# A change to a kernel

A Trainium2 kernel in raw Bass. Each change is traced through the code before it is run; then its result is given, and at the end why.

## The inputs

From the reference program:

~~~python
D_MODEL = 1024
BATCH = 1
SEQ = 512
DEPTH = 2
N_MIXERS = 2
N_A_LAYERS = (DEPTH + 1) // 2
N_B_LAYERS = DEPTH // 2
GDN_HEADS = 8
GDN_DK = 128
GDN_DV = 128
GDN_CONV = 4
GDN_CHUNK = 64
GDN_HK = GDN_HEADS * GDN_DK
GDN_HV = GDN_HEADS * GDN_DV
GDN_IN = 2 * GDN_HK + 2 * GDN_HV + 2 * GDN_HEADS
GDN_CONV_CH = 2 * GDN_HK + GDN_HV
DSW_GROUPS = ((128, 1), (512, 4), (2048, 16))
DSW_N_GROUPS = len(DSW_GROUPS)
DSW_HEADS = 8
DSW_DH = 64
DSW_HG = DSW_HEADS * DSW_DH
DSW_IN = 3 * DSW_N_GROUPS * DSW_HG
REL_BUCKETS = 32
REL_MAX_DIST = 2048
REL_HEADS = DSW_N_GROUPS * DSW_HEADS
FFN_HIDDEN = -(-8 * D_MODEL // (3 * 256)) * 256
RMS_EPS = 1e-6
HEAD_DIM = 64
ROPE_THETA = 10000.0
NORM_EPS = 1e-6
NEG = -1e30
BRANCH_W = D_MODEL // 2
N_BRANCH = 4
NSA_HEADS = BRANCH_W // HEAD_DIM
NSA_KV = 2
NSA_R = NSA_HEADS // NSA_KV
CMP_LEN = 32
CMP_STRIDE = 16
CMP_HIDDEN = 256
SEL_LEN = 64
SEL_TOPK = 16
NSA_WINDOW = 512
SEL_Q_CHUNK = 32
FORCE_BONUS = 1e3
SWA_KV = 2
Q_BLOCK = 128
def setup_inputs(seed=0):
    out = dict(first_inputs(seed))
    for name, value in second_inputs(seed + 1).items():
        if name != "x":
            out[name + "_2"] = value
    return out
def setup_inputs(seed=0):
    import zlib
    import numpy as np
    out = dict(_drawn_inputs(seed))
    spreads = {}
    factors = {'norm_mix': 2.973,
     'gdn_out_norm': 4.472,
     'dsw_q_norm': 27.738,
     'dsw_k_norm': 21.986,
     'swa_sinks_2': 200.0,
     'conv_b_2': 200.0,
     'conv_ln_b_2': 200.0,
     'ffn_conv_b_2': 69.671,
     'norm_ffn': 6.61,
     'rel_bias': 3.225,
     'norm_mix_pre_2': 4.893,
     'norm_mix_post_2': 28.946,
     'norm_ffn_pre_2': 13.969,
     'norm_ffn_post_2': 28.574,
     'nsa_cmp_pos_2': 60.165,
     'conv_ln_g_2': 64.0,
     'pool_scale_2': 11.294,
     'nsa_cmp_w1_2': 2.726}
    for name, (base, spread) in spreads.items():
        noise = np.random.default_rng([zlib.crc32(name.encode()), seed]).standard_normal(out[name].shape)
        drawn = base * np.exp(spread * noise) if base else spread * noise
        out[name] = jnp.asarray(drawn.astype(out[name].dtype))
    for name, factor in factors.items():
        out[name] = (out[name] * factor).astype(out[name].dtype)
    return out
~~~

## The kernel

This version passes the check below. Parts that the changes do not touch are left out, as marked.

~~~python
import math
from contextlib import ExitStack, contextmanager
import numpy as np
import concourse.bass as bass
from concourse import mybir
from concourse.alu_op_type import AluOpType as ALU
F32 = mybir.dt.float32
ACT = mybir.ActivationFunctionType
LOG_AND_EXP, GELU, SILU = 6, 11, 18
NEG_TOP = -3.0e38
AX = mybir.AxisListType
ds = bass.ds
P = 128
S = 512
D = 1024
KT = D // P
TT = S // P
# ... lines 18 to 20 left out
GH, GDK, GCONV, GC = 8, 128, 4, 128
BETA_ROWS = slice(32, 40)
GHK = GH * GDK
GCH = 3 * GHK
NCH = S // GC
LEVELS = 7
HC = GC // 2
WG, WH, WD = 3, 8, 64
# ... lines 29 to 48 left out
def constant_tables():
    p = np.arange(P)
    row, col = p[:, None], p[None, :]
# ... lines 52 to 56 left out
    near, far = row % HC, col[:, :HC]
# ... lines 58 to 110 left out
class Core:
    def __init__(self, nc, ctx, ins, out):
        self.nc, self.ins, self.out = nc, ins, out
        self.turn = 0
        self.ada_loaded = [ctx.enter_context(nc.semaphore(f"ada_loaded{i}")) for i in range(7)]
        self.vecs_late, self.rows_loaded = [ctx.enter_context(nc.semaphore(n)) for n in ("late_vectors_loaded", "decay_weights_loaded")]
        self.first_head = [ctx.enter_context(nc.semaphore(f"first_head_weights{i}")) for i in range(2)]
        self.x_kept = ctx.enter_context(nc.semaphore("residual_kept"))
        self.kept = nc.dram_tensor("residual", (P, KT, S), F32, kind="Internal").ap()
# ... lines 120 to 125 left out
        self.vec = sb("vectors", [P, 8 * P])
        self.mod = sb("modulation", [P, DEPTH * 48])
        self.cond = sb("cond", [P, KT])
        self.quarters_added = sb("quarters_added", [P, 32])
        self.gains = sb("modulated_gains", [P, DEPTH * 2 * KT])
        self.ident = sb("ident", [P, P])
        self.ones = sb("ones", [P, P])
        self.halves = sb("halves", [P, P])
# ... lines 134 to 137 left out
        self.ps = ctx.enter_context(nc.psum_tensor("psum", [P, 8, 512], F32))
# ... lines 139 to 141 left out
    def const(self, name, rows=P):
        w = TABLES[name].shape[1]
        return self.ins["constants"][0:rows, PLACES[name]:PLACES[name] + w]
    def column(self, name, n=0):
        return self.places[name] + n
# ... lines 147 to 149 left out
        bank, used = self.banks[self.turn], self.banks[1 - self.turn]
# ... lines 151 to 160 left out
def stream_weights(sp, c, steps, loads, loaded, done, first=0, ahead=0):
# ... lines 162 to 184 left out
def columns(w, n0, n):
    return w.rearrange("(k p) n -> p k n", p=P)[:, :, ds(n0, n)]
def set_up(c, ring, vec_rows, w_ab, scalars):
    nc, ins = c.nc, c.ins
    rows = []
    def vectors(name, ap, half=None):
# ... lines 191 to 205 left out
    loads, at = [], 0
    for name, ap, _ in rows:
# ... lines 208 to 210 left out
        for part, c0, w in parts:
            done = 0
            while done < n:
                r = at + done
                k = min(n - done, P - r % P)
                loads.append((r // P, r % P, k, c0, w, part[done:done + k, :]))
                done += k
# ... lines 218 to 225 stand in the diff
        x_loaded = sems[10:10 + TT]
        ada = Modulation(c, sems[14:19])
        cond_turned, selected, diagonal_ready, ones_loaded, inverted = sems[19:24]
        diagonal, row, cond_rows = c.h[:, 0, :], c.h[:, 1, :], c.slots[0][0:KT, 2 * D:2 * D + P]
        @block.gpsimd
        def _(pool):
            nc.gpsimd.memset(vec_rows[:, 7, :], 0.0).then_inc(cleared, 1)
            nc.gpsimd.memset(c.eps[:, :], EPS).then_inc(cleared, 1)
            nc.gpsimd.memset(w_ab[:, :, :], 0.0).then_inc(cleared, 1)
        @block.sync
        def _(sp):
            sp.dma_start(cond_rows[:, :], ins["c"].rearrange("a (k p) -> (a k) p", p=P)).then_inc(cond_loaded, 16)
# ... lines 238 to 252 stand in the diff
            nc.tensor.transpose(c.ps[:, 7, 0:KT], cond_rows[:, :], c.ident[0:KT, 0:KT]).then_inc(cond_turned, 1)
            for batch in range(2):
                for t in range(TT):
                    pe.wait_ge(x_loaded[t], 16)
                    for k in range(4 * batch, 4 * batch + 4):
                        if k == KT - 1:
                            pe.wait_ge(copied, 1)
                        last = nc.tensor.transpose(c.ps[:, k % (KT - 1), t * P:(t + 1) * P],
                                                   x_rows[:, t, k * P:(k + 1) * P], c.ident[:, :])
                        if t == TT - 1:
# ... lines 263 to 287 stand in the diff
            for t in range(TT):
                act.wait_ge(x_loaded[t], 16)
# ... lines 290 to 307 stand in the diff
            dve.wait_ge(cond_loaded, 32)
            ada.space(dve)
            nc.vector.tensor_reduce(c.quarters_added[:, :], c.ident[:, :].rearrange("p (q n) -> p n q", q=4), AX.X, ALU.add
                                    ).then_inc(selected, 1)
            for k in range(KT):
                dve.wait_ge(turned, k + 1)
                nc.vector.tensor_copy(c.x[:, k, :], c.ps[:, k % (KT - 1), :]).then_inc(copied, 1)
            dve.wait_ge(rooted, 1)
# ... lines 316 to 333 stand in the diff
    def __init__(self, c, sems, rows=5, columns=7):
        self.c, self.rows, self.columns = c, rows, columns
        self.spaced, self.multiplied, self.kept, self.turned, self.biased = sems
# ... lines 337 to 345 left out
    def load(self, engine, ring, n, half):
        ks = slice(half * (KT // 2), (half + 1) * (KT // 2))
        engine.dma_start(ring[self.place(n)][:, ks, :], columns(self.c.ins["w_ada"][0, :, :], n * 512, 512)[:, ks, :]
                         ).then_inc(self.c.ada_loaded[self.place(n)], 16)
    def multiply(self, pe, i, n, tile):
        c, nc = self.c, self.c.nc
        for k in range(KT):
            part = self.WIDE * (k % 4)
            last = nc.tensor.matmul(c.ps[part:part + self.WIDE, self.rows, :], self.standing[:, k, self.CENTRE - i:self.CENTRE - i + self.WIDE],
                                    tile[:, k, :], start=(i == 0 and k < 4), stop=(i == n - 1 and k >= KT - 4))
        last.then_inc(self.multiplied, 1)
    def keep(self, dve, n, row):
        dve.wait_ge(self.multiplied, n)
        self.c.nc.vector.tensor_copy(row, self.c.ps[:, self.rows, :]).then_inc(self.kept, 1)
    def turn(self, pe, n, row):
        c, nc = self.c, self.c.nc
        pe.wait_ge(self.kept, 1)
# ... lines 363 to 368 stand in the diff
        c.nc.vector.tensor_tensor(c.mod[:, 4 * first:4 * (first + n)], c.ps[:, self.columns, 0:4 * n],
                                  c.vec[:, b + 4 * first:b + 4 * (first + n)], ALU.add).then_inc(self.biased, 1)
        dve.wait_ge(self.biased, 1)
def modulated_gain(c, layer, half):
    g = c.column(("norm_mix", "norm_ffn")[half], layer * KT)
    m = layer * 48 + (1, 4)[half] * KT
    o = (layer * 2 + half) * KT
    return c.nc.vector.scalar_tensor_tensor(c.gains[:, o:o + KT], c.mod[:, m:m + KT], 1.0, c.vec[:, g:g + KT], ALU.add, ALU.mult)
def modulation(c, layer, part):
    return layer * 48 + part * KT
class Norm:
    def __init__(self, c, sems, diagonal, gain, shift=None, bank=0):
        self.c, self.diagonal, self.gain, self.shift, self.bank = c, diagonal, gain, shift, bank
        self.diagonal_ready, self.spread, self.scaled, self.ready = sems
    def scalar(self, act):
        c, nc = self.c, self.c.nc
        if self.shift is not None:
            for k in range(KT):
                act.wait_ge(self.scaled, k + 1)
                nc.scalar.activation(c.h[:, k, :], c.h[:, k, :], ACT.Identity, bias=self.shift(k)).then_inc(self.ready, 1)
    def tensor(self, pe):
        c, nc = self.c, self.c.nc
# ... lines 391 to 402 stand in the diff
CORE_BUSY = 6
def put_diagonal(c, to, column):
    return c.nc.vector.tensor_tensor(to.rearrange("p (t n) -> p t n", t=TT), c.ident[:, :].unsqueeze(1).to_broadcast([P, TT, P]),
                                     column[:, :].unsqueeze(2).to_broadcast([P, TT, P]), ALU.mult)
class RowStats:
    LAST = KT - 2
    def __init__(self, c, sems, square, total, bank):
        self.c, self.square, self.total, self.bank = c, square, total, bank
        self.squared, self.summed, self.spread, self.rooted = sems
    def square_tile(self, act, n, s, ap):
        act.wait_ge(self.summed, n + 1)
        self.c.nc.scalar.activation(self.square[:, s, :], ap, ACT.Square).then_inc(self.squared, 1)
    def parts(self, pe):
        pe.wait_ge(self.summed, self.LAST + 2)
        yield self.total[:, :]
        for s in range(2):
            pe.wait_ge(self.squared, self.LAST + s + 1)
# ... lines 420 to 422 left out
        for j, part in enumerate(self.parts(pe)):
# ... lines 424 to 433 left out
    def root(self, act):
        c, of = self.c, self.c.ps[:, self.bank, :]
        act.wait_ge(self.spread, 1)
        c.nc.scalar.activation(of, of, ACT.Ln, bias=c.eps[:, :], scale=1.0 / D).then_inc(self.rooted, 1)
        act.wait_ge(self.rooted, 1)
        c.nc.scalar.activation(of, of, ACT.Exp, scale=-0.5).then_inc(self.rooted, 1)
# ... lines 440 to 446 left out
def modulated(c, layer, half):
    gain, shift = (layer * 2 + half) * KT, modulation(c, layer, 3 * half)
    return lambda k: c.gains[:, gain + k:gain + k + 1], lambda k: c.mod[:, shift + k:shift + k + 1]
class ProjectOut:
    def __init__(self, c, load, kt, moving, loaded, done, freed, **before):
        self.c, self.load, self.kt, self.moving = c, load, kt, moving
        self.loaded, self.done, self.freed, self.before = loaded, done, freed, before
# ... lines 454 to 457 left out
    def sync(self, sp, ahead=0):
# ... lines 459 to 463 left out
    def vector(self, dve, finish, stats):
        def tile(n, s):
            dve.wait_ge(self.done, n + (self.first + 3))
            finish(n, self.c.ps[:, 4 * s, :]).then_inc(self.freed, 1)
        stats.begin(dve)
        with dve.Fori(0, stats.LAST // 2) as i:
            for s in range(2):
                tile(i * 2 + s, s)
                stats.add_tile(dve, i * 2 + s, s)
        for s in range(2):
            tile(stats.LAST + s, s)
# ... lines 475 to 484 left out
class SevenProducts:
# ... lines 486 to 489 left out
    HALF = S // 2
    KH = FT // 2
# ... lines 492 to 498 left out
        self.before = 0
        self.folded, self.half_done, self.done, self.combined, self.t_in, self.t_hidden, self.multiplied, self.link = sems[2:10]
    def block(self, slot, b, kc=4):
        return slot[:, b * 512:b * 512 + kc * P]
    def operand(self, hidden, name, k):
        at = {"b11": 0, "b21": 0, "b22": 1, "t3": 1}
        if name in at:
            far = name in ("b21", "b22")
            of = self.hidden if hidden else self.c.h
# ... lines 508 to 512 left out
    def sync(self, sp, load_in, load_out, ahead=False):
# ... lines 514 to 561 left out
    def whole_products(self, pe, q, s, g, ks, ready=None):
        c, nc, at = self.c, self.c.nc, slice(q * self.HALF, (q + 1) * self.HALF)
# ... lines 564 to 605 left out
        late = whole or lead
        ORDER = ((self.P1, self.A11, "b11"), (self.P2, self.A12, "b21"), (self.P6, self.S2, "t2"), (self.P7, self.S3, "t3"),
                 (self.P4, self.A22, "t4"), (self.P5, self.S1, "t1"), (self.P3, self.S4, "b22"))
        def products(s, bank, hidden, k0, kc, begin, end, folds, first=False):
# ... lines 610 to 656 left out
        to, a, b = ((t1, b12, b11), (t2, b22, t1), (b12, b22, b12), (t4, b21, t2))[n]
# ... lines 658 to 679 left out
        near, far = self.hidden[:, ds(i, 1), :], self.hidden[:, ds(i + self.KH, 1), :]
# ... lines 681 to 694 left out
        near, far = slice(0, self.HALF), slice(self.HALF, S)
# ... lines 696 to 720 left out
def first_ffn_weights(c, sp, layer, steps=range(2)):
# ... lines 722 to 725 left out
class LayerAhead:
# ... lines 727 to 733 left out
        self.rows = sb("bias_rows_here", [WH, 4, 256])
# ... lines 735 to 769 left out
    def scale_rows(self, dve, q, u, part):
        c, nc = self.c, self.c.nc
        to = self.scaled[:, ds(q, 1), :]
        if part == 0:
            dve.wait_ge(self.half_loaded[u], q * 16 + 16)
        for at in (2 * part, 2 * part + 1):
            k = 4 * u + at
            row, col = self.tile[:, u, at:at + 1, :], c.cond[:, k:k + 1]
# ... lines 778 to 793 left out
    def add_bias(self, dve):
        c, nc, n = self.c, self.c.nc, 4 * ADA_FIRST
        at, b = 4 * ADA_TILES * self.layer, c.column("b_ada") + 4 * ADA_TILES * self.layer
        dve.wait_ge(self.summed, 1)
        nc.vector.tensor_tensor(c.mod[:, at:at + n], c.ps[:, 2, 0:n], c.vec[:, b:b + n], ALU.add).then_inc(self.biased, 1)
        dve.wait_ge(self.biased, 1)
        modulated_gain(c, self.layer, 0)
def swiglu(c, layer, ahead=None):
    nc = c.nc
    w_in, w_out = c.ins["w_ffn_in"][layer, :, :], c.ins["w_ffn_out"][layer, :, :]
    with c.nc.sbuf_tensor(f"ffn_hidden{layer}", [P, FT, S], F32) as hidden:
        with c.stage(gate=[P, 2, S], up=[P, 2, S], total=[P, S], square=[P, 2, S], sums_in=[P, 3, KT // 2, S // 2],
# ... lines 806 to 811 left out
            norm = Norm(c, sems[12:16], None, *modulated(c, layer, 1), bank=FFN_BANK)
# ... lines 813 to 929 left out
def pair_weights(c, engine, n, pair, loaded):
    for g in range(2):
        engine.dma_start(SevenProducts.tile_in(c, pair, g),
                         columns(c.ins["gdn_w_in"][0, :, :], n * P + (2 * pair + g) * GHK, P)).then_inc(loaded, 16)
class DecayRows:
    G, E, B = range(3)
    AB, COLS, VECS = 4, 4, (7, 6)
    def __init__(self, c, sems, st, ring, vec_rows, decay_rows, decay_cols, w_ab, scalars):
        self.c, self.ring, self.vec_rows = c, ring, vec_rows
        self.decay_rows, self.decay_cols, self.w_ab, self.scalars = decay_rows, decay_cols, w_ab, scalars
# ... lines 940 to 961 stand in the diff
    def modulate(self, pe, i):
        n = ADA_FIRST + i
        at = Modulation.place(n)
        pe.wait_ge(self.c.ada_loaded[at], 64 if at == ADA_AGAIN else 32)
        self.ada.multiply(pe, i, ADA_ROWS, self.ring[at])
    def turn(self, pe):
        c, nc = self.c, self.c.nc
        self.ada.turn(pe, ADA_ROWS, self.row)
        pe.wait_ge(self.rows_stacked, 4)
        for t in range(TT):
            last = nc.tensor.transpose(c.ps[:, self.COLS, t * P:(t + 1) * P], self.stacked[:, t * P:(t + 1) * P], c.ident[:, :])
        last.then_inc(self.turned, 1)
    def scalar(self, act):
        c, nc, G, E, B = self.c, self.c.nc, self.G, self.E, self.B
        work, stacked, decay_rows, scalars = self.work, self.stacked, self.decay_rows, self.scalars
        link = Links(act, self.links[0])
        self.norm.scalar(act)
        act.wait_ge(c.rows_loaded, 80)
        link.do(nc.scalar.activation(scalars[:, 2:3], scalars[:, 0:1], ACT.Exp))
        nc.scalar.activation(scalars[:, 3:4], scalars[:, 2:3], ACT.Copy, scale=-1.0).then_inc(self.rate_ready, 1)
# ... lines 982 to 986 left out
        nc.scalar.activation(decay_rows[0:GH, E, :], decay_rows[0:GH, G, :], ACT.Exp).then_inc(self.e_ready, 1)
        act.wait_ge(self.rest_ready, 1)
        act.wait_ge(self.cleared, 1)
# ... lines 990 to 1001 left out
    def sum_rows(self, dve, consts, loaded):
        nc, G = self.c.nc, self.G
        work, decay_rows, scalars = self.work, self.decay_rows, self.scalars
# ... lines 1005 to 1020 left out
    def keep_vectors(self, dve):
        c, nc = self.c, self.c.nc
        dve.wait_ge(self.late_turned, 1)
        dve.wait_ge(self.projected, 1)
        nc.vector.tensor_copy(c.vec[:, 2 * P:4 * P], c.ps[:, self.VECS[0], 2 * P:4 * P])
        nc.vector.tensor_copy(c.vec[:, 4 * P:8 * P], c.ps[:, self.VECS[1], :])
# ... lines 1027 to 1032 left out
class HeadProducts(SevenProducts):
# ... lines 1034 to 1045 left out
        nc, b, at = self.c.nc, lambda j: self.block(self.c.slots[pair], j), n * 8 + 4 * pair
# ... lines 1047 to 1061 left out
    def multiply(self, pe, n, pair, which, first=False):
        c, nc, at = self.c, self.c.nc, n * 8 + 4 * pair
# ... lines 1064 to 1093 left out
        nc, p, at, step = self.c.nc, self.product, n * 8 + 4 * pair, n * 2 + pair
# ... lines 1095 to 1105 left out
    def combine_late(self, dve, n, pair, c1, c2):
        nc, p, at, step = self.c.nc, self.product, n * 8 + 4 * pair, n * 2 + pair
        u2, u3, u4 = (self.work[:, j, :] for j in range(3))
        far = slice(self.HALF, S)
        dve.wait_ge(self.done, step + 1)
        nc.vector.tensor_tensor(u4, u2, p(self.P5), ALU.add).then_inc(self.link, 1)
        self.put(c2, far, u3, p(self.P5))
        dve.wait_ge(self.link, at + 4)
        self.put(c1, far, u4, p(self.P3))
def gdn_heads(c, st, ring, vec_rows, decay_rows, decay_cols, w_ab, scalars):
    nc = c.nc
# ... lines 1117 to 1123 stand in the diff
        kb = root[:, 1, :]
        (consts, freed, filtered, convolved, silued, squared, summed, rooted, normed,
         picked, spread, kb_ready, exponent, decayed, products, k_turned, v_turned, q_decayed, dve_link,
# ... lines 1127 to 1129 left out
        LINKS, TAPS_LINKS = 1, 3 * (GCONV - 2)
        raw = [st[name][:, GH - 1, :] for name in ("qk", "lt", "kd")]
        def z(n):
# ... lines 1133 to 1145 stand in the diff
        @block.gpsimd
        def _(pool):
            nc.gpsimd.memset(rows.stacked, 0.0).then_inc(rows.cleared, 1)
            seven.gpsimd(pool)
        @block.tensor
        def _(pe):
            def head(n, s, follow):
# ... lines 1153 to 1159 left out
                pe.wait_ge(squared, n * 2 + 2)
# ... lines 1161 to 1192 left out
                for t in range(TT):
                    at = slice(t * P, (t + 1) * P)
                    last = nc.tensor.matmul(c.ps[:, 4, at], qkv[:, 1, at], kb[:, at], start=True, stop=True)
                last.then_inc(products, 1)
            rows.project(pe)
            seven.multiply(pe, 0, 0, (P1, P2, P6, P7, P4), first=True)
# ... lines 1199 to 1204 stand in the diff
            rows.modulate(pe, 3)
            rows.turn(pe)
            seven.multiply(pe, 0, 1, (P5, P3), first=True)
# ... lines 1208 to 1214 left out
        def _(act):
# ... lines 1216 to 1218 left out
            def filter_tile(n, s, t):
# ... lines 1220 to 1222 left out
                nc.scalar.activation(two_qkv[:, s, t, :], raw[t], ACT.Copy,
                                     scale=c.vec[:, ds(n + (cw + 3 * 24 + t * GH), 1)]).then_inc(filtered, 1)
# ... lines 1225 to 1227 left out
            def begin(n, s):
                filter_tile(n, s, 0)
                filter_tile(n, s, 1)
                for at in (slice(0, GH), BETA_ROWS):
                    nc.scalar.activation(picks[at, s, :], c.ones[at, :], ACT.Copy, scale=hot[at, ds(n, 1)]).then_inc(picked, 1)
# ... lines 1233 to 1267 left out
        def _(dve):
# ... lines 1269 to 1285 left out
            def head(n, s, follow):
# ... lines 1287 to 1325 left out
                flat = decay.rearrange("p t n -> p (t n)")
                nc.vector.tensor_tensor(st["qk"][:, ds(n, 1), :], c.ps[:, 7, :], flat, ALU.mult)
                made = c.ps[:, 4, :].rearrange("p (t n) -> p t n", t=TT)
# ... lines 1329 to 1335 stand in the diff
            seven.sum_input(dve, 1, rows.norm.ready)
            dve.wait_ge(rows.projected, 1)
            seven.sum_input(dve, 2, rows.norm.ready)
# ... lines 1339 to 1347 stand in the diff
            seven.combine_early(dve, 0, 1, raw[2], z(0))
            seven.combine_late(dve, 0, 1, raw[2], z(0))
            with dve.Fori(0, GH // 2 - 1) as i:
# ... lines 1351 to 1354 left out
class CoreOut(SevenProducts):
# ... lines 1356 to 1360 left out
    def load(self, sp, pair):
        for g in range(2):
            sp.dma_start(self.tile_in(self.c, pair % 2, g), columns(self.c.ins["gdn_w_out"][0, :, :], (2 * pair + 1 - g) * P, P)
                         ).then_inc(self.loaded[pair % 2], 16)
    def operand(self, hidden, name, k):
        at = {"b11": 0, "b21": 0, "b22": 1, "t3": 1}
# ... lines 1367 to 1370 left out
        nc, b, at = self.c.nc, lambda j: self.block(self.c.slots[pair % 2], j), 4 * pair
# ... lines 1372 to 1382 left out
    def multiply(self, pe, pair, which):
# ... lines 1384 to 1418 left out
    def combine(self, dve, pair, finish, early):
        nc, at, p = self.c.nc, 4 * pair, lambda r: self.product(pair, r)
        u2, u3, u4, u1 = (self.work[:, j, :] for j in range(4))
        c1, c2 = (self.tiles[:, 2 * (pair % 2) + j, :] for j in range(2))
        near, far = slice(0, self.HALF), slice(self.HALF, S)
# ... lines 1424 to 1444 left out
    def vector(self, dve, finish, stats):
        stats.begin(dve)
        for pair in range(self.PAIRS):
            self.combine(dve, pair, finish, True)
            if pair:
                for s in range(2):
                    stats.add_tile(dve, 2 * pair - 2 + s, s)
            self.combine(dve, pair, finish, False)
# ... lines 1453 to 1458 left out
def gdn_core(c, layer, st, tu, uu):
    nc = c.nc
    HALF = GH // 2
    nw, og = st["lt"], st["qd"]
    with c.stage(levels=[P, LEVELS, HC], masked=[P, 2, S], pairs=[P, 2, S], inner=[P, 2, S], scaled=[P, ADA_LATE, S],
# ... lines 1464 to 1515 left out
        def _(pool):
# ... lines 1517 to 1541 left out
            for k in range(KT):
                half, at = k // (KT // 2), k % (KT // 2)
                row, col = tile[:, half, at, :], c.cond[:, k:k + 1]
# ... lines 1545 to 1561 left out
            def turn(h):
                pe.wait_ge(started, h + 1)
                if h >= 2:
                    pe.wait_ge(t_begun, h)
                first, bank = pair_of[h % 4], 4 if h == 1 else 6
                for at in CHUNKS:
                    for b in BLOCKS:
                        nc.tensor.matmul(c.ps[b, bank, at], first[b, at], c.ident[b, b], start=True, stop=True)
                    for b, other in CROSSED:
                        last = nc.tensor.matmul(c.ps[other, bank + 1, at], c.ident[b, b], first[b, at],
                                                start=True, stop=True)
                last.then_inc(turned, 1)
# ... lines 1574 to 1867 left out
def gated_deltanet(c, layer):
    nc = c.nc
    with ExitStack() as ctx:
        sb = lambda name, shape: ctx.enter_context(nc.sbuf_tensor(name, shape, F32))
        st = {"z": sb("silu_z", [P, GH, S]), "qd": sb("q_decayed", [P, GH, S]), "qk": sb("qk_decayed", [P, GH, S]),
              "lt": sb("l_transposed", [P, GH, S]), "kbg": sb("keys_beta_decay", [P, GH, S]),
              "kd": sb("keys_to_end", [P, GH, S]), "vb": sb("values_beta", [P, GH, S]),
              "ends": sb("decay_of_chunks", [P, GH, NCH])}
        ring = [st[name][:, :, :] for name in ("z", "qd", "qk", "lt", "kbg", "kd", "vb")]
        with (nc.sbuf_tensor("decay_rows", [BETA_ROWS.stop, 3, S], F32) as rows, nc.sbuf_tensor("decay_cols", [P, TT, 4 * GH], F32) as cols,
              nc.sbuf_tensor("vector_rows", [P, 8, P], F32) as vec_rows, nc.sbuf_tensor("decay_scalars", [GH, 4], F32) as scalars):
# ... lines 1879 to 1905 left out
        at = 4 * max(g - 1, 0)
# ... lines 1907 to 1913 left out
        nc, b, at = self.c.nc, lambda j: self.block(self.c.slots[m % 2], j), 4 * (m - 1)
# ... lines 1915 to 1919 left out
        nc, b, at = self.c.nc, lambda j: self.block(self.c.slots[m % 2], j), 4 * (m - 1)
# ... lines 1921 to 1924 left out
        bank, half = self.PLACE[r]
# ... lines 1926 to 1929 left out
        far, half = name in ("b21", "b22"), name == "b22"
        return self.h_of[m // (WH // 2)][:, k + far * (KT // 2), half * self.HALF:(half + 1) * self.HALF]
    def multiply(self, pe, m, which):
        c, nc, at, g = self.c, self.c.nc, 4 * (m - 1), m // (WH // 2)
# ... lines 1934 to 1955 left out
        nc, p, at = self.c.nc, self.product, 4 * (m - 1)
# ... lines 1957 to 1966 left out
        nc, p, at = self.c.nc, self.product, 4 * (m - 1)
# ... lines 1968 to 1977 left out
    for part in (1, 0, 2):
# ... lines 1979 to 1982 left out
def window_attention(c, layer, scratch, biases, o_groups, neg_max, sums, tile):
    nc = c.nc
    NP = WH // 2
    NM, NR = WG * NP, WG * NP * TT
    with c.stage(square=[P, 2, S], root=[P, 2, 8], key_root=[P, S], q_two=[P, 2, S], k_two=[P, 2, S], v_rows=[P, 2, TT, P],
# ... lines 1988 to 1996 left out
        norm = Norm(c, sems[32:36], None, *modulated(c, layer, 0), bank=NORM_BANK)
# ... lines 1998 to 2003 left out
        Q, K, V, SUMS, SCORES, TURNED, OUT = 0, 1, 2, 3, 4, 6, 7
        column = lambda of, r: of[:, :].rearrange("p (g n a b) -> p g n a b", g=WG, n=NP, a=2)[:, r // 16, r // TT % NP, :, r % TT]
# ... lines 2006 to 2149 left out
            def turn(r):
                b, first, nk = keys(r)
                pe.wait_ge(exped, 2 * r + 2)
                if r:
                    pe.wait_ge(turned_copied, r)
                for j in range(2 * nk):
                    a = j // nk
                    last = nc.tensor.transpose(c.ps[:, TURNED, j * P:(j + 1) * P],
                                               probs[:, r % 2, a, (j % nk) * P:(j % nk + 1) * P], c.ident[:, :])
                last.then_inc(turned, 1)
# ... lines 2160 to 2201 left out
            def keep(m, part):
                if m in (0, LAST):
                    act.wait_ge(projected, 2 * (m == LAST) + part + 1)
                    of = c.ps[:, (K, Q)[part], :]
                else:
                    act.wait_ge(seven.combined, 4 * m)
                    of = qk_raw[:, 1 - part, :]
                if m:
                    act.wait_ge(summed, 2 * m - 1 + part)
                nc.scalar.activation(square[:, part, :], of, ACT.Square).then_inc(squared, 1)
                if m >= 2:
                    act.wait_ge(scored, TT * (m - 1))
                nc.scalar.activation((k_two, q_two)[part][:, m % 2, :], of, ACT.Copy).then_inc(kept, 1)
# ... lines 2215 to 2361 left out
        (consts, masked, ordered, dve_link, differed, exped, weighed, widened, spread, scaled, added, pool_added, next_cleared, x_back) = sems[:14]
# ... lines 2363 to 2465 left out
        at = SLOT - (n // 2 + 1) * self.kt * P
# ... lines 2467 to 2488 left out
def dilated_attention(c, layer, ahead, scratch):
    nc = c.nc
    with ExitStack() as ctx:
# ... lines 2492 to 2494 left out
        with nc.sbuf_tensor("biases", [P, WH, 4, P], F32) as biases:
# ... lines 2496 to 2500 left out
    at = c.column(name)
# ... lines 2502 to 2511 left out
WIDE = {QA0: Q_A, QA1: Q_A + P, QD0: Q_D, QD1: Q_D + P}
# ... lines 2513 to 2527 left out
    sems = c.next_sems()
    for s, tile in enumerate(compressed_weights(c)):
        sp.wait_ge(done, FT + 3 * SevenProducts.PAIRS + 1 + s)
        for half in range(2):
# ... lines 2532 to 2552 left out
        nc, b, at = self.c.nc, lambda j: self.block(self.c.slots[slot], j), 4 * q
# ... lines 2554 to 2558 left out
        nc, b, at = self.c.nc, lambda j: self.block(self.c.slots[slot], j), 4 * q
# ... lines 2560 to 2567 left out
        far, half = name in ("b21", "b22"), name == "b22"
        return self.c.h[:, k + far * (KT // 2), half * self.HALF:(half + 1) * self.HALF]
    def multiply(self, pe, q, slot, far_free):
        c, nc, at = self.c, self.c.nc, 4 * q
# ... lines 2572 to 2591 left out
        nc, p, at = self.c.nc, self.product, 4 * q
        u2, u3, u4 = (self.work[:, j, :] for j in range(3))
        c1, c2, near, far = self.raw[:, t, :], self.raw[:, t + 1, :], slice(0, self.HALF), slice(self.HALF, S)
# ... lines 2595 to 2632 left out
        at = br * 8 + g * 4
# ... lines 2634 to 2653 left out
        norm = Norm(c, sems[39:43], None, layer_gain(c, "norm_mix_pre_2", layer), bank=NORM_BANK)
# ... lines 2655 to 2659 left out
        after = c.next_sems()
# ... lines 2661 to 2668 left out
            def load(g, j):
                sp.wait_ge(projected, g * 4 + (j + 1))
                attend_step(c, sp, layer, g, j, STEPS[j], HALVES, WIDE, loaded[j % 2])
# ... lines 2672 to 2910 left out
            def const(dst, src):
                act.dma_start(dst, src).then_inc(consts, 16)
# ... lines 2913 to 3131 left out
        of = ((t1, b12, b11), (t2, b22, t1), (t3, b22, b12), (t4, b21, t2))
        if n in (1, 3):
            dve.wait_ge(self.t_in, (n + 1) // 2)
        to, a, b = of[n]
# ... lines 3136 to 3180 left out
def conv_pool_gates(c, layer, o_conv, o_pool, gates, sums_in, early):
    nc, w_in, w_gate = c.nc, c.ins["w_in_2"], c.ins["w_gate_2"]
    CT = BW // P
# ... lines 3184 to 3383 left out
    def __init__(self, c, sems, out, gain, square, total, diagonal, next_norm=True):
        self.next_norm = next_norm
        self.c, self.out, self.gain, self.square, self.total, self.diagonal = c, out, gain, square, total, diagonal
# ... lines 3387 to 3429 left out
        late = self.late_tiles()
# ... lines 3431 to 3468 left out
    def vector(self, dve):
        self.begin(dve)
        with dve.Fori(0, KT // 2 - 1) as i:
            for s in range(2):
                self.add_tile(dve, i * 2 + s, s, i * 2 + s)
        self.add_tile(dve, KT - 2, 0, KT - 2)
        self.cross_tile(dve, KT - 1, 1, KT - 1)
        self.finish_vector(dve)
# ... lines 3477 to 3515 left out
class HalfTail:
# ... lines 3517 to 3519 left out
    SEMS = 12
    def __init__(self, c, sems, q, room, gain):
        self.c, self.q, self.gain = c, q, gain
        self.total, self.late, self.diagonal, self.next_diagonal = room
        (self.turned, self.rooted, self.inverted, self.diagonal_ready, self.spread, self.scaled, self.added, self.link,
         self.z_summed, self.next_ready, self.next_spread, self.ready) = sems
        self.tokens, self.columns = slice(q * self.HS, (q + 1) * self.HS), slice(q * self.TQ, (q + 1) * self.TQ)
# ... lines 3527 to 3627 left out
    def vector(self, dve):
        c, nc, n = self.c, self.c.nc, self.N
        dve.wait_ge(self.late_kept, 1)
        nc.vector.tensor_tensor(self.late[:, self.XZ, :], self.x(n), self.z(n), ALU.mult).then_inc(self.late_done, 1)
        dve.wait_ge(self.late_done, 2)
        self.invert(dve)
        self.scale(dve, range(0, self.POOL))
        self.energy(dve)
        self.scale(dve, range(self.POOL, KT))
        self.next_invert(dve)
        for k in range(self.POOL, KT):
            dve.wait_ge(self.scaled, k + 1)
            nc.vector.tensor_tensor(self.x(k), self.x(k), self.z(k), ALU.add).then_inc(self.link, 1)
        dve.wait_ge(self.added, self.POOL)
        dve.wait_ge(self.link, 5 + KT - self.POOL)
        self.normalise(dve, range(KT))
# ... lines 3644 to 3662 left out
    def load(self, sp, layer, n):
        i, b = n // len(BRANCHES), BRANCHES[n % len(BRANCHES)]
        w = self.c.ins["w_branch_2"].rearrange("l b (k p) n -> p l b k n", p=P)
        for g in range(2):
            at = (i + g * (KT // 2)) * P
            sp.dma_start(self.buffer(n)[:, g * BW:(g + 1) * BW].rearrange("p (k n) -> p k n", n=P),
                         w[:, ds(layer, 1), b, :, ds(at, P)].rearrange("p l k n -> p (l k) n")).then_inc(self.loaded[n % self.BUFFERS], 16)
# ... lines 3670 to 3779 left out
            def keep(j):
                act.wait_ge(done, 2 + KT + j + 1)
                nc.scalar.activation(half(c.h, j), y(j), ACT.Copy, scale=post(ORDER[j][1])).then_inc(kept, 1)
                if j >= 2:
                    act.wait_ge(summed, j - 1)
                nc.scalar.activation(square[:, j % 2, YY, :], y(j), ACT.Square).then_inc(taken, 1)
                act.wait_ge(kept, j + 1)
                nc.scalar.activation(square[:, j % 2, ZZ, :], half(c.h, j), ACT.Square).then_inc(squared, 1)
# ... lines 3788 to 3900 left out
        def keep(t, k, n):
            nc.scalar.activation(c.h[:, k, :], c.h[:, k, :], ACT.Copy, scale=self.gain(k)).then_inc(self.kept, 1)
            if self.next_norm:
                act.wait_ge(self.kept, n + 1)
                nc.scalar.activation(self.square[:, t, self.ZZ, :], c.h[:, k, :], ACT.Square).then_inc(self.squared, 1)
            else:
                act.sem_inc(self.squared, 1)
# ... lines 3908 to 3924 left out
    def vector(self, dve):
        c, ffn = self.c, self.out
        self.begin(dve)
        def combine(i, m):
            ffn.combine_out(dve, i, m, c.h[:, ds(i * 2 + m, 1), :], c.h[:, ds(i * 2 + (m + ffn.PAIRS), 1), :])
        with dve.Fori(0, ffn.PAIRS // 2 - 1) as i:
            for m in range(2):
                combine(i, m)
                for t in range(2):
                    self.add_tile(dve, i * 4 + (2 * m + t), t, i * 2 + (m + t * ffn.PAIRS))
        i = ffn.PAIRS // 2 - 1
        combine(i, 0)
        for t in range(2):
            self.add_tile(dve, 4 * i + t, t, 2 * i + t * ffn.PAIRS)
        combine(i, 1)
        for j, t in enumerate(self.late_tiles()):
            self.cross_tile(dve, KT - 2 + j, t, 2 * i + 1 + t * ffn.PAIRS)
        self.finish_vector(dve)
class FinalPairs(AddNormedPairs):
    X_BANKS, Z_BANKS, HALVES = (0, 2, 3), (4, 5, 6, 7), 2 * TT
# ... lines 3945 to 3951 left out
    def turn(self, of, b, bank):
        c = self.c
        t, half = b // 2, b % 2
        for j in range(KT // 2):
            last = c.nc.tensor.transpose(c.ps[:, bank, j * P:(j + 1) * P], of[:, half * (KT // 2) + j, t * P:(t + 1) * P], c.ident[:, :])
        return last
# ... lines 3958 to 4147 left out
~~~

## The check

Each version is built for the chip and then run in the instruction-level simulator with its race detector on. The run must end, and the outputs must be finite and agree with the reference within bounds. A version can fail by a data race, a semaphore race, a deadlock, NaN or inf, wrong values, a read of memory that it has not written, or a refusal by the build. The simulator fills memory that was never written with NaN and refuses most reads of bytes that still belong to an earlier tile.

## Change 1, to the kernel above

~~~diff
--- before.py
+++ after.py
@@ -218,8 +218,7 @@
         at += n
     assert 7 * P < at <= 8 * P
     early = [x for x in loads if x[0] < 2]
-    late = [x for x in loads if x[0] >= 2]
-    c.late_vectors = 16 * len(late)
+    c.late_vectors = [x for x in loads if x[0] >= 2]
     x_rows = ring[X_ROWS].rearrange("p h s -> p (h s)").rearrange("p (t n) -> p t n", t=TT)
     with c.stage() as (block, sems):
         (cond_loaded, vecs_loaded, cleared, turned, copied, cond_ready, squared, rooted) = sems[:8]
@@ -238,15 +237,8 @@
             sp.dma_start(c.ident[:, :], c.const("ident")).then_inc(cond_loaded, 16)
             for t in range(2):
                 sp.dma_start(x_rows[:, t, :], ins["x"][0, t * P:(t + 1) * P, :]).then_inc(x_loaded[t], 16)
-            for n in range(ADA_FIRST):
+            for n in ADA_NEAR + ADA_FAR:
                 ada.load(sp, ring, n, 0)
-            sp.wait_ge(cleared, 1)
-            for tile, r, k, c0, w, src in late:
-                sp.dma_start(vec_rows[r:r + k, tile, c0:c0 + w], src).then_inc(c.vecs_late, 16)
-            sp.wait_ge(squared, TT)
-            pair_weights(c, sp, 0, 0, c.first_head[0])
-            sp.wait_ge(copied, KT)
-            sp.dma_start(c.kept, c.x[:, :, :]).then_inc(c.x_kept, 16)
         @block.tensor
         def _(pe):
             pe.wait_ge(cond_loaded, 32)
@@ -263,25 +255,23 @@
                             last.then_inc(turned, 1)
             pe.wait_ge(ada.spaced, 2)
             pe.wait_ge(copied, KT)
-            for n in range(ADA_FIRST):
-                if n == 2:
-                    pe.wait_ge(diagonal_ready, 1)
-                    pe.wait_ge(ones_loaded, 16)
-                    nc.tensor.matmul(c.ps[:, NORM_BANK, :], c.ones[:, :], diagonal, start=True, stop=True)
-                if n == 3:
-                    pe.wait_ge(vecs_loaded, 16 * len(early))
-                    for t in range(2):
-                        last = nc.tensor.transpose(c.ps[:, 1, t * P:(t + 1) * P], vec_rows[:, t, :], c.ident[:, :])
-                    last.then_inc(turned, 1)
+            for i, n in enumerate(ADA_NEAR):
                 pe.wait_ge(c.ada_loaded[n], 32)
-                ada.multiply(pe, n, ADA_FIRST, ring[n])
+                ada.multiply(pe, i, len(ADA_NEAR), ring[n])
             pe.wait_ge(selected, 1)
-            ada.turn(pe, ADA_FIRST, row)
+            ada.turn(pe, len(ADA_NEAR), row)
+            pe.wait_ge(diagonal_ready, 1)
+            pe.wait_ge(ones_loaded, 16)
+            nc.tensor.matmul(c.ps[:, NORM_BANK, :], c.ones[:, :], diagonal, start=True, stop=True)
+            pe.wait_ge(vecs_loaded, 16 * len(early))
+            for t in range(2):
+                last = nc.tensor.transpose(c.ps[:, 1, t * P:(t + 1) * P], vec_rows[:, t, :], c.ident[:, :])
+            last.then_inc(turned, 1)
         @block.scalar
         def _(act):
             for t in range(2, TT):
                 act.dma_start(x_rows[:, t, :], ins["x"][0, t * P:(t + 1) * P, :]).then_inc(x_loaded[t], 16)
-            for n in range(2):
+            for n in ADA_NEAR:
                 ada.load(act, ring, n, 1)
             act.wait_ge(cond_turned, 1)
             nc.scalar.activation(c.cond[:, :], c.ps[:, 7, 0:KT], ACT.Silu).then_inc(cond_ready, 1)
@@ -290,18 +280,13 @@
                 nc.scalar.activation(c.slots[0][:, 0:D], x_rows[:, t, :], ACT.Square,
                                      accum_out=c.small[:, 1, t:t + 1]).then_inc(squared, 1)
                 act.wait_ge(squared, t + 1)
-            act.wait_ge(cleared, 3)
+            act.wait_ge(cleared, 2)
             nc.scalar.activation(c.small[:, 0, :], c.small[:, 1, :], ACT.Sqrt, bias=c.eps[:, :], scale=1.0 / D).then_inc(rooted, 1)
-            ada.load(act, ring, 2, 1)
             act.dma_start(c.ones[:, :], c.const("ones")).then_inc(ones_loaded, 16)
             for tile, r, k, c0, w, src in early:
                 act.dma_start(vec_rows[r:r + k, tile, c0:c0 + w], src).then_inc(vecs_loaded, 16)
-            ada.load(act, ring, 3, 1)
-            act.dma_start(c.halves[:, :], c.const("halves")).then_inc(c.rows_loaded, 16)
-            for part, at in enumerate((slice(0, GH), BETA_ROWS)):
-                act.dma_start(w_ab[:, :, at], columns(ins["gdn_w_in"][0, :, :], GCH + GHK + part * GH, GH)).then_inc(c.rows_loaded, 16)
-            act.dma_start(scalars[:, 0:1], ins["gdn_a_log"].rearrange("a h -> h a")).then_inc(c.rows_loaded, 16)
-            act.dma_start(scalars[:, 1:2], ins["gdn_dt_bias"].rearrange("a h -> h a")).then_inc(c.rows_loaded, 16)
+            for n in ADA_FAR:
+                ada.load(act, ring, n, 1)
         @block.vector
         def _(dve):
             dve.wait_ge(cond_ready, 1)
@@ -316,18 +301,18 @@
             nc.vector.reciprocal(c.rstd[:, :], c.small[:, 0, :]).then_inc(inverted, 1)
             dve.wait_ge(inverted, 1)
             put_diagonal(c, diagonal, c.rstd).then_inc(diagonal_ready, 1)
+            ada.keep(dve, len(ADA_NEAR), row)
             dve.wait_ge(turned, KT + 1)
             nc.vector.tensor_copy(c.vec[:, 0:2 * P], c.ps[:, 1, 0:2 * P]).then_inc(copied, 1)
             dve.wait_ge(copied, KT + 1)
-            ada.keep(dve, ADA_FIRST, row)
-            ada.add_bias(dve, 0, ADA_FIRST)
-            modulated_gain(c, 0, 0)
+            ada.first_gain(dve, 0)
 ADA_TILES = 12
 ADA_FIRST = 4
 ADA_REST = ADA_TILES - ADA_FIRST
 ADA_ROWS = 4
 ADA_LATE = ADA_REST - ADA_ROWS
 ADA_AGAIN = 1
+ADA_NEAR, ADA_FAR = (0, 2), (1, 3)
 X_ROWS = 6
 class Modulation:
     WIDE, CENTRE = P // 4, P // 4 - 1
@@ -363,6 +348,17 @@
         for t in range(4):
             last = nc.tensor.matmul(c.ps[:, self.columns, t:4 * n:4], row[:, t * P:(t + 1) * P], c.quarters_added[:, 0:n], start=True, stop=True)
         last.then_inc(self.turned, 1)
+    def first_gain(self, dve, half):
+        c, b, g = self.c, self.c.column("b_ada"), self.c.column("norm_mix")
+        of = lambda ap: ap.rearrange("p (q h t) -> p h q t", q=2, h=2)[:, half, :, :]
+        ks, scale = slice(4 * half, 4 * half + 4), slice(KT + 4 * half, KT + 4 * half + 4)
+        dve.wait_ge(self.turned, 1)
+        c.nc.vector.tensor_tensor(of(c.mod[:, 0:4 * ADA_FIRST]), c.ps[:, self.columns, 0:8].rearrange("p (q t) -> p q t", q=2),
+                                  of(c.vec[:, b:b + 4 * ADA_FIRST]), ALU.add).then_inc(self.biased, 1)
+        dve.wait_ge(self.biased, 1)
+        c.nc.vector.scalar_tensor_tensor(c.gains[:, ks], c.mod[:, scale], 1.0, c.vec[:, g + 4 * half:g + 4 * half + 4],
+                                         ALU.add, ALU.mult).then_inc(self.biased, 1)
+        dve.wait_ge(self.biased, 2)
     def add_bias(self, dve, first, n):
         c, b = self.c, self.c.column("b_ada")
         dve.wait_ge(self.turned, 1)
@@ -391,12 +387,12 @@
         if self.diagonal is not None:
             pe.wait_ge(self.diagonal_ready, 1)
             nc.tensor.matmul(c.ps[:, self.bank, :], c.ones[:, :], self.diagonal[:, :], start=True, stop=True).then_inc(self.spread, 1)
-    def vector(self, dve):
+    def vector(self, dve, ks=range(KT)):
         c, nc = self.c, self.c.nc
         if self.diagonal is not None:
             put_diagonal(c, self.diagonal, c.rstd).then_inc(self.diagonal_ready, 1)
             dve.wait_ge(self.spread, 1)
-        for k in range(KT):
+        for k in ks:
             nc.vector.scalar_tensor_tensor(c.h[:, k, :], c.x[:, k, :], self.gain(k), c.ps[:, self.bank, :], ALU.mult, ALU.mult
                                            ).then_inc(self.ready if self.shift is None else self.scaled, 1)
 NORM_BANK, FFN_BANK, ENERGY_BANK, BUSY_BANK = 3, 7, 1, 2
@@ -940,22 +936,40 @@
         (self.late_turned, self.projected, self.cleared, self.rows_stacked, self.turned, act_link, dve_link, self.rate_ready,
          self.log_ready, self.scanned, self.e_ready, self.sum_ready, self.beta_ready, self.be_ready, self.rest_ready) = sems[:15]
         self.links = act_link, dve_link
-        self.norm = Norm(c, sems[15:19], None, *modulated(c, 0, 0), bank=NORM_BANK)
+        unused = sems[15]
+        self.norm = Norm(c, [unused, unused, sems[17], sems[18]], None, *modulated(c, 0, 0), bank=NORM_BANK)
         self.ada = Modulation(c, sems[19:24])
+        self.far = Modulation(c, [unused] + sems[24:27] + [sems[16]], rows=6, columns=5)
         self.work, self.stacked, self.row = st["qk"][0:GH, 1:5, :], st["qk"][:, 5, :], st["qk"][:, 6, :]
-        self.resets = st["lt"][0:GH, 6, :]
+        self.resets = st["z"][0:GH, 6, :]
     def project(self, pe):
         c, nc = self.c, self.c.nc
-        pe.wait_ge(c.rows_loaded, 80)
         for k in range(KT):
+            if k % 4 == 0:
+                n = ADA_FAR[k // 4]
+                pe.wait_ge(c.ada_loaded[n], 32)
+                self.far.multiply(pe, k // 4, len(ADA_FAR), self.ring[n])
+            if k == 0:
+                pe.wait_ge(c.rows_loaded, 80)
+            if k == 4:
+                self.far.turn(pe, len(ADA_FAR), self.row)
             pe.wait_ge(self.norm.ready, k + 1)
             last = nc.tensor.matmul(c.ps[0:BETA_ROWS.stop, self.AB, :], self.w_ab[:, k, :], c.h[:, k, :],
                                     start=(k == 0), stop=(k == KT - 1))
         last.then_inc(self.projected, 1)
-        pe.wait_ge(c.vecs_late, c.late_vectors)
+    def turn_vectors(self, pe):
+        c, nc = self.c, self.c.nc
+        pe.wait_ge(c.vecs_late, 16 * len(c.late_vectors))
         for t in range(2, 8):
             last = nc.tensor.transpose(c.ps[:, self.VECS[t // 4], t % 4 * P:(t % 4 + 1) * P], self.vec_rows[:, t, :], c.ident[:, :])
         last.then_inc(self.late_turned, 1)
+    def load_inputs(self, sp):
+        c, ins = self.c, self.c.ins
+        sp.dma_start(c.halves[:, :], c.const("halves")).then_inc(c.rows_loaded, 16)
+        for part, at in enumerate((slice(0, GH), BETA_ROWS)):
+            sp.dma_start(self.w_ab[:, :, at], columns(ins["gdn_w_in"][0, :, :], GCH + GHK + part * GH, GH)).then_inc(c.rows_loaded, 16)
+        sp.dma_start(self.scalars[:, 0:1], ins["gdn_a_log"].rearrange("a h -> h a")).then_inc(c.rows_loaded, 16)
+        sp.dma_start(self.scalars[:, 1:2], ins["gdn_dt_bias"].rearrange("a h -> h a")).then_inc(c.rows_loaded, 16)
     def load(self, sp, i):
         for half in range(2):
             self.ada.load(sp, self.ring, ADA_FIRST + i, half)
@@ -1117,7 +1131,7 @@
     G, E, B = range(3)
     with c.stage(two_qkv=[P, 2, 3, S], picks=[BETA_ROWS.stop, 2, P], hot=[BETA_ROWS.stop, GH], chunkmask=[P, P]) as (
             block, sems, two_qkv, picks, hot, chunkmask):
-        rows = DecayRows(c, sems[31:55], st, ring, vec_rows, decay_rows, decay_cols, w_ab, scalars)
+        rows = DecayRows(c, sems[31:58], st, ring, vec_rows, decay_rows, decay_cols, w_ab, scalars)
         root = vec_rows.rearrange("p t n -> p (t n)").rearrange("p (a s) -> p a s", a=2)
         square = root
         decay = root[:, 0, :].rearrange("p (t n) -> p t n", t=TT)
@@ -1133,13 +1147,19 @@
             return st["z"][:, ds(n, 1), :].rearrange("p a s -> p (a s)")
         @block.sync
         def _(sp):
+            rows.load_inputs(sp)
+            sp.dma_start(c.kept, c.x[:, :, :]).then_inc(c.x_kept, 16)
+            pair_weights(c, sp, 0, 0, c.first_head[0])
             for at in (slice(0, GH), BETA_ROWS):
                 sp.dma_start(hot[at, :], c.const("hot8", GH)).then_inc(consts, 16)
             sp.dma_start(rows.resets, c.const("resets", GH)).then_inc(consts, 16)
             sp.dma_start(chunkmask[:, :], c.const("chunkmask")).then_inc(consts, 16)
             for i in range(2):
                 rows.load(sp, i)
+            for tile, r, k, c0, w, src in c.late_vectors:
+                sp.dma_start(vec_rows[r:r + k, tile, c0:c0 + w], src).then_inc(c.vecs_late, 16)
             pair_weights(c, sp, 0, 1, c.first_head[1])
+            sp.wait_ge(rows.far.multiplied, len(ADA_FAR))
             for i in range(2, ADA_ROWS):
                 rows.load(sp, i)
             seven.sync(sp)
@@ -1199,6 +1219,7 @@
             rows.modulate(pe, 0)
             seven.multiply(pe, 0, 0, (P5, P3), first=True)
             rows.modulate(pe, 1)
+            rows.turn_vectors(pe)
             seven.multiply(pe, 0, 1, (P1, P2), first=True)
             rows.modulate(pe, 2)
             seven.multiply(pe, 0, 1, (P6, P7, P4), first=True)
@@ -1329,7 +1350,10 @@
                 near, far = (st["lt"][half, ds(n, 1), :].rearrange("p a (t n) -> p (a t) n", t=TT) for half in (slice(HC, P), slice(0, HC)))
                 nc.vector.tensor_tensor(near, made[0:HC, :, :], decay[0:HC, :, :], ALU.mult)
                 nc.vector.tensor_tensor(far[:, :, 0:HC], made[HC:P, :, HC:P], decay[HC:P, :, HC:P], ALU.mult).then_inc(freed, 1)
-            rows.norm.vector(dve)
+            rows.norm.vector(dve, range(0, 4))
+            rows.far.keep(dve, len(ADA_FAR), rows.row)
+            rows.far.first_gain(dve, 1)
+            rows.norm.vector(dve, range(4, KT))
             dve.wait_ge(c.x_kept, 16)
             seven.sum_input(dve, 0, rows.norm.ready)
             rows.begin_sums(dve)
@@ -1339,9 +1363,9 @@
             rows.sum_rows(dve, consts, 64)
             seven.sum_input(dve, 3, rows.norm.ready)
             rows.weigh_beta(dve)
-            rows.keep_vectors(dve)
             seven.combine_early(dve, 0, 0, raw[0], raw[1])
             seven.combine_late(dve, 0, 0, raw[0], raw[1])
+            rows.keep_vectors(dve)
             rows.ada.keep(dve, ADA_ROWS, rows.row)
             convolve(0, 0, (0, 1))
             rows.finish(dve)
~~~

### Trace

1. Hunks in order.
- `c.late_vectors` changes from a count to a list.
- Set-up sync queue: loads tiles `ADA_NEAR + ADA_FAR`, and drops the late vectors, the first head weights and the `c.kept` copy.
- Set-up PE: multiplies only tiles 0 and 2 (bank 5), turns them (bank 7), then does the bank 3 spread and the bank 1 vector turn.
- Set-up scalar queue: `cleared` wait becomes 2, and the `rows_loaded` DMAs leave.
- Set-up DVE: `ada.keep` moves up, and `first_gain(dve, 0)` replaces bias and gain.
- `first_gain` is new. `Norm.vector` takes `ks`.
- `DecayRows`: new `far` (banks 6 and 5), shared `unused` semaphore, `resets` moved to `st["z"]`, far work in `project`, split `turn_vectors`, new `load_inputs`.
- `gdn_heads`: semaphores 31:58, new DMAs, `turn_vectors` after `modulate(1)`, norm split in two, `keep_vectors` after `combine_late(0, 0)`.

2. Do the near tiles land in the right columns? `multiply` with i=0,1 puts tile 0 in row 0 and tile 2 in row 1. `turn` with n=2 writes columns `t:8:4`, so tile 0 gives 0..3 and tile 2 gives 4..7. `of(...)` with half 0 selects mod columns 0..3 and 8..11, and half 1 selects 4..7 and 12..15, which are tiles 1 and 3. The scale slice is 8..11 and then 12..15, and gains are 0..3 and then 4..7. All shapes of the bias addition are [P, 2, 4]. The arithmetic agrees with `modulated_gain(c, 0, 0)`.

3. Can the set-up stage stall? PE waits on `kept`. DVE increments it after `multiplied` reaches 2, and PE reaches that before `diagonal_ready` and `ones_loaded`. DVE then waits `turned` KT+1 = 9, which PE increments after the bank 3 matmul. The early loads on the scalar queue need `cond_turned`, the x loads, `cleared` at 2 and the earlier squares. No cycle. Banks 5 and 7 are reused after `copied` KT and after `cond_ready`, on which the DVE standing work depends.

4. Is `cleared` at 2 enough for `c.eps`? The increments come from the memsets of `vec_rows`, `eps` and `w_ab` in that order on one queue, which the Trainium skill (GPSIMD Engine Reference) describes as completing only when all eight cores signal. Each core takes its share in order, so 2 covers `eps`. The `w_ab` memset is followed by its DMA only in the next stage. The stage exit is left out, but the next stage already depends on it for `c.x`.

5. Count of moved inputs: `load_inputs` gives 16 + 2·16 + 16 + 16 = 80, matching both waits for 80. `consts` is 2·16 + 16 + 16 = 64, matching `sum_rows(dve, consts, 64)`. `vecs_late` is waited for at 16 times the list length.

6. Does the far path deadlock? At k=0 PE waits `ada_loaded[1]` at 32, multiplies tile 1, then projects k=0..3 as `norm.ready` reaches 1..4. DVE scales those from `range(0, 4)` and ACT adds the shift and raises `norm.ready`, without needing far. At k=4 PE multiplies tile 3 (`multiplied`=2) and waits `kept`. DVE is at `far.keep` waiting for 2 and copies bank 6 to `row`. PE turns into bank 5, and DVE adds the bias. `biased` goes 1, 2 and is waited for at 2. DVE then scales k=4..7, and ACT reads `c.mod` shift columns 4..7 only after `scaled` 5 and up. This closes without a cycle.

7. Are the far tiles still intact? Tile 1 is in `st["qd"]` and tile 3 in `st["lt"]`. The old `resets` row sat in `lt` and would have overwritten tile 3, but it is now `st["z"][0:GH, 6, :]`, over consumed tile 0. The reload of place 1 follows `sp.wait_ge(rows.far.multiplied, len(ADA_FAR))`, so `ada_loaded[1]` is 32 for the far wait and 64 only later. `row` at `st["qk"][:, 6, :]` covers consumed tile 2. Its second write is after `far.turned`, so PE's reads have ended.

8. Bank 5: `rows.modulate(0)` starts after `project`, which needs `norm.ready` 8, later than `first_gain`'s bank 5 read. Bank 6: `turn_vectors` follows the far copy. Bank 7: `rows.turn` waits `kept`, which DVE increments after `keep_vectors`. Whether `seven` products for pair 1 use bank 6 or 7 is left out.

9. Semaphores: `DecayRows` indexes up to 26 in a 27-long slice. Whether 55..57 are claimed elsewhere is in lines left out. The `unused` one has no printed increment or wait through these paths.

10. `c.kept` reads `c.x` by DMA. DVE waits `c.x_kept` 16 before the first `sum_input`, and the norm only reads `c.x`. Late vectors go into `vec_rows` tiles 2..7 and are turned after the wait. `square` and `root` alias `vec_rows`, but their head 0 writes need `convolve`, which DVE issues after `keep_vectors` has waited `late_turned`. Closed.

11. What did the old position of `keep_vectors` provide? It writes `c.vec[:, 2 * P:4 * P]` and `c.vec[:, 4 * P:8 * P]` by two `tensor_copy` calls that carry no `then_inc`. The fifteen named `DecayRows` semaphores include none for vectors kept. Formerly `combine_early` and `combine_late` followed on DVE, with `.then_inc(self.link, 1)` and `dve.wait_ge(self.link, at + 4)`. That wait, met by later instructions on an in-order engine, implied that the copies had finished, and any ACT wait on the combined raw tiles implied it too.

12. Who reads those columns first? A candidate is ACT's `filter_tile`, which reads `raw[t]` with `scale=c.vec[:, ds(n + (cw + 3 * 24 + t * GH), 1)]`; where `cw` lies is left out. For head 0, `raw[0]` and `raw[1]` are the outputs of `combine_*(dve, 0, 0, raw[0], raw[1])`, so its natural gate is that combination. Now n=0: DVE finishes `combine_late`, raw is ready and ACT may filter. DVE meanwhile is still at `late_turned`, or in the copies into `c.vec`. The only increment printed after the copies and before `convolve(0, 0, (0, 1))` is `ada.kept`, waited for by PE in `rows.turn`. Nothing printed carries the copies to ACT.

13. Same engine: `convolve(0, 0, (0, 1))` follows `ada.keep`, whose completion DVE does not wait for. Its taps presumably come from `c.vec` too. The Trainium skill (VectorE: DVE Perf Modes) warns that DRAIN does not make a same-engine read-after-write safe, though one intervening op removed the measured case. The former `link` wait stood in this gap and no longer does. The body of `convolve`, the waits in lines 1220 to 1222 and lines 1027 to 1032 are left out, so a hidden signal cannot be excluded.

14. Weighing: the tile split, far gain, counts and buffer moves all close. The open place is the moved `keep_vectors`, where the order between its copies and ACT's reads of `c.vec` rested on the combination that used to come after. The forecast is an unordered write and read of `c.vec` between DVE and ACT, met at head 0. The lesser risks are the unseen claims on semaphores 55 to 57 and on banks 6 and 7.

Verdict before the run: it fails with a data race (chance of passing: 35 in 100).

### Result

The version failed with a semaphore race.

~~~text
SemaphoreRace: Pool (I-244) clears semaphore 173:bank1_2 from 3 to 0 but is not ordered after these increments of it, which may then land after it:
  Pool (I-57) (incremented it to 3)
~~~

## Trying a fix

The message says that Pool I-244 clears `bank1_2` from 3 to 0 without being ordered after the increment by Pool I-57 that made it 3. In `set_up`, index 2 of `sems[:8]` is `cleared`, and its third increment belongs to the memset of `w_ab`. The change lowers the ACT wait from 3 to 2 and deletes the sync queue's wait for 1, so no printed wait counts that third increment. Step 4 of the trace asked only whether 2 covers `c.eps`. The clear is likely that of the next stage's entry; Pool program order does not carry it past the completion. A wait for 3 inside the stage would repair it. The ACT wait is the place: it stood at 3 before. It also restores the counted end of the `w_ab` memset ahead of the DMAs in `load_inputs`. The other set-up semaphores on printed lines keep a full count.

~~~diff
--- before.py
+++ after.py
@@ -281,5 +281,5 @@
                                      accum_out=c.small[:, 1, t:t + 1]).then_inc(squared, 1)
                 act.wait_ge(squared, t + 1)
-            act.wait_ge(cleared, 2)
+            act.wait_ge(cleared, 3)
             nc.scalar.activation(c.small[:, 0, :], c.small[:, 1, :], ACT.Sqrt, bias=c.eps[:, :], scale=1.0 / D).then_inc(rooted, 1)
             act.dma_start(c.ones[:, :], c.const("ones")).then_inc(ones_loaded, 16)
~~~

With the wait at 3, ACT counts all three Pool memsets before it leaves the stage, so the clear follows the last increment as it did before the change. The memsets wait on nothing printed in that block, so no cycle arises. The run stopped at a clear near the start of the next stage, so faults there may have been hidden: the moved `keep_vectors` against `filter_tile`, semaphores 55 to 57, and banks 6 and 7. Chance of passing: 70 in 100.

The patched version passed the check.

The run confirms that a wait for 3 satisfies the check; the patched version was not run on a chip. The patch cures the fault. It holds ACT's `Sqrt`, and what ACT issues after it, until the `w_ab` memset ends; a wait for 3 in set-up's Pool block should also serve, but was not run. Placing the clear at stage entry was a guess. "Step 4 of the trace asked only" is false: it also mentions the `w_ab` memset.

## Why change 1 failed

The rule comes from the message: a clear must be ordered after every earlier increment of the semaphore, its own engine's included. Before the change, ACT's wait counted all three.

On a chip the order is likewise not promised: the GPSIMD page says completion gates only what waits on the semaphore. Whether the clear could really overtake the late increment depends on stage-end code not printed, so harm is unclear.

The trace in hindsight. Step 4 went wrong. It passed the `w_ab` memset with "the next stage already depends on it for `c.x`". A dependence through `c.x` orders DVE's copies, not Pool's third memset. Its narrower claim, that a count of 2 covers `c.eps`, is not what the run refuted.

The verdict foresaw a failure but of the wrong kind. Steps 12 to 14 took the moved `keep_vectors` for a likely data race. The patched version keeps that move and passes, so the check found no race in it. Step 3's "No cycle" and the counts of 80 and 64 in step 5 stand. Step 9 considered whether semaphores were claimed twice, not whether each one's last increment was awaited before the stage ended.

To carry over. When a wait's threshold is lowered or a wait is removed, find for each increment of the semaphore what still orders it before the clear: a wait that counts it, or another path. Do so even where the clearing engine is the one that increments it.
